# A change to a kernel

A Trainium2 kernel in raw Bass. Each change is traced through the code before it is run; then its result is given, and at the end why.

## The inputs

From the reference program:

~~~python
D_MODEL = 1024
BATCH = 1
SEQ = 1024
DEPTH = 1
DEC_BATCH = 8
DEC_SEQ = 4
PAST_LEN = 4096
PAGE_SIZE = 128
HEAD_DIM = 64
ATT_WIDTH = D_MODEL // 2
ATT_HEADS = ATT_WIDTH // HEAD_DIM
ATT_BRANCHES = ((128, 1), (512, 4), (2048, 16))
ATT_WINDOW = max(w for w, _ in ATT_BRANCHES)
ATT_SCALE = HEAD_DIM ** -0.5
HGRN_WIDTH = D_MODEL // 2
HGRN_DK = 128
HGRN_DV = 128
HGRN_HEADS = HGRN_WIDTH // HGRN_DK
HGRN_CHUNK = 64
MIX_WIDTH = ATT_WIDTH + HGRN_WIDTH
IN_SPLITS = (ATT_WIDTH, ATT_WIDTH, ATT_WIDTH, HGRN_WIDTH, HGRN_WIDTH, HGRN_WIDTH, HGRN_WIDTH)
IN_COLS = sum(IN_SPLITS)
N_KEYS = 128
N_EXPERTS = N_KEYS * N_KEYS
PEER_HEADS = 8
PEER_DKEY = 256
PEER_TOPK = 16
PEER_BLOCK = 128
EPS = 1e-6
kernel_name = "hybrid_dilated_attn_hgrn2_peer_step"
_drawn_inputs = setup_inputs
def setup_inputs(seed: int = 0) -> dict:
    key = jax.random.key(seed)
    ks = jax.random.split(key, 20)
    f32 = jnp.float32
    win_buf = min(ATT_WINDOW, PAST_LEN)
    nrm = lambda k, shape, s: jax.random.normal(k, shape, f32) * s
    return {
        "x_prompt": nrm(ks[0], (BATCH, SEQ, D_MODEL), 1.0),
        "x_sample": nrm(ks[1], (DEC_BATCH, DEC_SEQ, D_MODEL), 1.0),
        "cache_k_win": nrm(ks[2], (DEPTH, DEC_BATCH, win_buf, ATT_HEADS, HEAD_DIM), 1.0),
        "cache_v_win": nrm(ks[3], (DEPTH, DEC_BATCH, win_buf, ATT_HEADS, HEAD_DIM), 1.0),
        "state_hgrn": nrm(ks[4], (DEPTH, DEC_BATCH, HGRN_HEADS, HGRN_DK, HGRN_DV), 0.5),
        "norm1_w": 1.0 + nrm(ks[5], (DEPTH, D_MODEL), 0.02),
        "w_in": nrm(ks[6], (DEPTH, D_MODEL, IN_COLS), D_MODEL ** -0.5),
        "hgrn_norm_w": 1.0 + nrm(ks[7], (DEPTH, HGRN_DV), 0.02),
        "hgrn_lb_logits": nrm(ks[8], (DEPTH + 1, HGRN_WIDTH), 0.1),
        "w_out": nrm(ks[9], (DEPTH, MIX_WIDTH, D_MODEL), MIX_WIDTH ** -0.5),
        "norm2_w": 1.0 + nrm(ks[10], (DEPTH, D_MODEL), 0.02),
        "peer_wq": nrm(ks[11], (DEPTH, D_MODEL, PEER_HEADS * PEER_DKEY), D_MODEL ** -0.5),
        "peer_sub_keys": nrm(ks[12], (DEPTH, PEER_HEADS, 2, N_KEYS, PEER_DKEY // 2), (PEER_DKEY // 2) ** -0.5),
        "peer_u": nrm(ks[13], (DEPTH, N_EXPERTS, D_MODEL), D_MODEL ** -0.5),
        "peer_v": nrm(ks[14], (DEPTH, N_EXPERTS, D_MODEL), 0.5),
        "norm_f_w": 1.0 + nrm(ks[15], (D_MODEL,), 0.02),
    }
def setup_inputs(seed=0):
    import zlib
    import numpy as np
    out = dict(_drawn_inputs(seed))
    spreads = {}
    factors = {}
    for name, (base, spread) in spreads.items():
        noise = np.random.default_rng([zlib.crc32(name.encode()), seed]).standard_normal(out[name].shape)
        drawn = base * np.exp(spread * noise) if base else spread * noise
        out[name] = __import__('jax').numpy.asarray(drawn.astype(out[name].dtype))
    for name, factor in factors.items():
        out[name] = (out[name] * factor).astype(out[name].dtype)
    return out
~~~

## The kernel

This version passes the check below. Parts that the changes do not touch are left out, as marked.

~~~python
from contextlib import ExitStack
import concourse.bass as bass
from concourse import mybir
F32 = mybir.dt.float32
F16 = mybir.dt.float16
I32 = mybir.dt.int32
U32 = mybir.dt.uint32
ALU = mybir.AluOpType
ACT = mybir.ActivationFunctionType
AX = mybir.AxisListType
P = 128
D = 1024
# ... lines 13 to 15 left out
NS = SB * ST
T = SEQ + NS
TT = SEQ // P
# ... lines 19 to 25 left out
PH, PK, TOPK = 8, 128, 16
LOWEST = -3.0e38
# ... lines 28 to 40 left out
ROWS = 2 * P
TD = T - ROWS
# ... lines 43 to 55 left out
SHIFT = (NB - ST) // 4
# ... lines 57 to 60 left out
def load_expert(sp, x, slots, e, k, loaded):
    v, acts, gates = slots
    sp.dma_start(v[:, k, :], x["experts"][e * PK:(e + 1) * PK, D:2 * D]).then_inc(loaded[k], 16)
    sp.dma_start(acts[:, k, :], x["acts"][e]).then_inc(loaded[k], 16)
    sp.dma_start(gates[:, k, :], x["gates"][e]).then_inc(loaded[k], 16)
def shift_window(sp, x, n, windows_shifted):
    name, b, quarter = ("k", "v")[n % 2], n // 8, n // 2 % 4
    at0, at1 = quarter * SHIFT, (quarter + 1) * SHIFT
    sp.dma_start(x[f"{name}_win_sample"][b, at0:at1, :],
                 x[f"cache_{name}"][b, at0 + ST:at1 + ST, :]).then_inc(windows_shifted, 16)
SHIFTS_IN, SHIFTS_ATTEND = 12, 36
class Rows:
    def __init__(self, nc, c, m, x, half, name):
        sem = lambda n: c.enter_context(nc.semaphore(f"{name}_{n}"))
        self.half, self.table = half, x["experts"]
        self.slots, self.sums, self.row = m["row_slots"], m["row_sums"], m["x_row"]
        self.index, self.weight = m["row_index"], m["row_weight"]
# ... lines 78 to 87 left out
    def dot(self, dve, k):
# ... lines 89 to 94 left out
        dve.tensor_tensor_reduce(self.slots[:, s, 0:D], self.slots[:, s, 0:D], self.row, 1.0, 0.0,
                                 ALU.mult, ALU.add, self.dots[:, s:s + 1]).then_inc(self.dot_ready, 1)
    def scale(self, act, k):
# ... lines 98 to 103 left out
        act.activation(self.scaled[:, s:s + 1], self.acts[:, s:s + 1], ACT.Copy,
                       scale=self.weight[:, self.half, k:k + 1]).then_inc(self.scale_ready, 1)
    def add(self, dve, k):
# ... lines 107 to 111 left out
        dve.scalar_tensor_tensor(out=total, in0=self.slots[:, s, D:2 * D], scalar=self.scaled[:, s:s + 1], in1=total,
                                 op0=ALU.mult, op1=ALU.add).then_inc(self.row_added, 1)
# ... lines 114 to 155 left out
def project_in(nc, x, m, kv_out, windows_shifted):
    psum, xn, feat, at = m["psum"], m["xn"], m["feat"], m["at"]
    parts = xn.bitcast(F16).rearrange("p c (k t) -> p c k t", k=2)
    with ExitStack() as c:
# ... lines 160 to 190 left out
        def _(sp):
# ... lines 192 to 207 left out
        def _(pool):
# ... lines 209 to 213 left out
            pool.iota(m["io16"].bitcast(I32), pattern=[[1, 16]], base=0, channel_multiplier=0).then_inc(consts_ready, 1)
            pool.memset(m["eps"], EPS).then_inc(consts_ready, 1)
            pool.wait_ge(consts_ready, 5)
            pool.tensor_copy(m["io16"], m["io16"].bitcast(I32)).then_inc(consts_ready, 1)
            pool.wait_ge(consts_ready, 6)
        @block.scalar
        def _(act):
# ... lines 221 to 234 left out
            for q in range(DC):
                act.wait_ge(x_scaled, q + 1)
                act.copy(parts[:, q, 0, :], sq[:, q % 2, :]).then_inc(x_hi_ready, 1)
# ... lines 238 to 245 left out
        def _(pe):
# ... lines 247 to 271 left out
            for i in range(2):
                for p in range(2):
                    pe.wait_ge(w_lo_ready, (5 + i) * 2 + p + 1)
                    n0 = (2 * i + p) * 9
                    for t in range(9):
                        rows = P if t < TT else NS
                        pe.wait_ge(tile_free, n0 + t + 1)
                        for q in range(DC):
                            for w_part, x_part in PRODUCTS:
                                last = pe.matmul(psum[0:rows, 6 + (n0 + t) % 2, 0:256],
                                                 parts[:, q, x_part, t * P:t * P + rows], w_parts[:, p, w_part, q, :],
# ... lines 283 to 288 left out
        def _(dve):
# ... lines 290 to 299 left out
            def x_low_part(q):
                dve.wait_ge(x_hi_ready, q + 1)
                dve.tensor_tensor(parts[:, q, 1, :], sq[:, q % 2, :], parts[:, q, 0, :],
# ... lines 303 to 340 left out
def attend_prompt(nc, x, m, kv_out, windows_shifted):
    psum, at, arena = m["psum"], m["at"], m["arena"]
    with ExitStack() as c:
# ... lines 344 to 355 left out
        assert word <= WORDS
# ... lines 357 to 370 left out
        PAIRS = 2
        BLOCKS = PAIRS * 2 * TT
        TILES = PAIRS * TT
        tile = [n // 2 % TT for n in range(BLOCKS)]
        pieces = [1 if i < 4 else 2 for i in tile]
        before = [sum(pieces[:n]) for n in range(BLOCKS + 1)]
        PIECES = before[-1]
        SPARE = 4
        @block.sync
        def _(sp):
# ... lines 381 to 386 left out
        def _(pool):
# ... lines 388 to 393 left out
        def _(pe):
            with pe.Fori(0, H // 2 // PAIRS) as turns:
                def scores(n):
                    pair, half, i = n // (2 * TT), n % 2, tile[n]
                    r = slice(64 * half, 64 * half + 64)
# ... lines 399 to 410 left out
                def turn(n):
                    i = tile[n]
                    pe.wait_ge(exp_ready, turns * BLOCKS + n + 1)
                    for b in range(pieces[n]):
                        pe.wait_ge(piece_copied, turns * PIECES + before[n] + b + SPARE - 1)
                        for k in range(4 * b, min(i + 1, 4 * b + 4)):
                            last = pe.transpose(psum[:, 4 + (before[n] + b) % 2, (k % 4) * P:(k % 4 + 1) * P],
                                                probs[:, n % 2, k * P:(k + 1) * P], m["ident"])
                        last.then_inc(piece_ready, 1)
                def values(n):
                    pair, half, i = n // (2 * TT), n % 2, tile[n]
                    pe.wait_ge(piece_copied, turns * PIECES + before[n + 1] + SPARE)
                    pe.sem_inc(settled["pe"], 1)
                    pe.wait_ge(out_copied, turns * TILES + n // 2 + 1)
                    pe.sem_inc(settled["pe"], 1)
                    for k in range(i + 1):
                        last = pe.matmul(psum[:, 6 + n // 2 % 2, 64 * half:64 * half + 64],
                                         turned[:, n % 2, k * P:(k + 1) * P],
                                         arena[:, bass.ds(V0 + k * 512 + turns * (PAIRS * P) + pair * P + 64 * half, 64)],
                                         start=k == 0, stop=k == i)
                    last.then_inc(values_ready, 1)
                def turn_out(t):
                    pe.wait_ge(out_scaled, turns * TILES + t + 1)
# ... lines 434 to 444 left out
                turn_out(TILES - 1)
        @block.vector
        def _(dve):
            dve.sem_inc(scores_read, 2)
            dve.wait_ge(bias_loaded, 16)
            with dve.Fori(0, H // 2 // PAIRS) as turns:
                def add_bias(n):
# ... lines 452 to 454 left out
                    dve.wait_ge(piece_copied, turns * PIECES + SPARE + (before[n - 1] if n else -pieces[-1]))
                    dve.sem_inc(settled["dve"], 1)
                    scores = psum[:, 2 * (n % 2):2 * (n % 2) + 2, :].rearrange("p a b -> p (a b)")
                    dve.tensor_tensor_reduce(probs[:, n % 2, 0:width], scores[:, 0:width],
                                             bias[:, SEQ - width:SEQ], 1.0, LOWEST, ALU.add, ALU.max,
# ... lines 460 to 463 left out
                def scale_out(t):
# ... lines 465 to 468 left out
                    dve.tensor_tensor(out_tok[:, t % 2, :].rearrange("p (h d) -> p h d", h=2),
                                      psum[:, 6 + t % 2, 0:P].rearrange("p (h d) -> p h d", h=2),
                                      inv[:, t % 2, :].unsqueeze(2).broadcast_to([P, 2, 64]),
# ... lines 472 to 476 left out
                scale_out(TILES - 1)
        @block.scalar
        def _(act):
# ... lines 480 to 482 left out
            with act.Fori(0, H // 2 // PAIRS) as turns:
# ... lines 484 to 489 left out
                def copy_pieces(n):
# ... lines 491 to 493 left out
                    for b in range(pieces[n]):
                        s, e = 512 * b, min(width, 512 * b + 512)
                        act.wait_ge(piece_ready, turns * PIECES + before[n] + b + 1)
                        act.copy(turned[:, n % 2, s:e],
                                 psum[:, 4 + (before[n] + b) % 2, 0:e - s]).then_inc(piece_copied, 1)
                def copy_out(t):
                    pair, i = divmod(t, TT)
                    act.wait_ge(out_turned, turns * TILES + t + 1)
# ... lines 502 to 511 left out
                copy_out(TILES - 2)
                copy_out(TILES - 1)
def hgrn(nc, x, m, windows_shifted):
    psum, at, feat, mix, hi = m["psum"], m["at"], m["feat"], m["mix"], m["hi"]
    GT = 4 * T
    with ExitStack() as c:
# ... lines 518 to 531 left out
        assert word <= WORDS, word
# ... lines 533 to 556 left out
        def _(sp):
# ... lines 558 to 568 left out
        def _(act):
# ... lines 570 to 591 left out
        def _(pe):
# ... lines 593 to 603 left out
            def pairs_and_updates(t):
                tok = slice(t * P, (t + 1) * P)
# ... lines 606 to 611 left out
                for j in range(4):
                    if t >= 1:
                        pe.wait_ge(update_read, G * (4 * t + j - 3))
                    rows = slice(CH * j, CH * j + CH)
# ... lines 616 to 638 left out
            tok = slice(SEQ, T)
# ... lines 640 to 656 left out
            for n in range(2 * G):
                g, half = divmod(n, 2)
# ... lines 659 to 662 left out
                last = pe.matmul(psum[:, 4 + n % 4, :].rearrange("p (b v) -> p b v", b=4),
                                 k_tok[0:NS, TT, g * P:(g + 1) * P],
                                 hi_only[:, 4 * half:4 * half + 4, g * P:(g + 1) * P], start=True, stop=True)
# ... lines 666 to 682 left out
        def _(dve):
# ... lines 684 to 687 left out
            for g in range(G):
                dve.tensor_tensor(eq[:, g, 0:SEQ].rearrange("p (n c) -> p n c", c=CH), chunks[:, g],
                                  chunks[:, g, :, mid:mid + 1].broadcast_to([P, NCH, CH]), ALU.subtract)
                dve.tensor_tensor(eq[:, g, SEQ:T].rearrange("p (n c) -> p n c", c=ST), chunks_s[:, g],
                                  chunks_s[:, g, :, mid_s:mid_s + 1].broadcast_to([P, SB, ST]), ALU.subtract)
# ... lines 693 to 697 left out
            dve.tensor_tensor(carry[:, :, 1:NCH], ends[:, :, 0:NCH - 1], chunks[:, :, 1:NCH, mid], ALU.add)
# ... lines 699 to 714 left out
            for t in range(TT):
# ... lines 716 to 718 left out
                dve.tensor_tensor(masked, psum[:, 2, :].rearrange("p (g t) -> p g t", g=G),
                                  causal.unsqueeze(1).broadcast_to([P, G, P]), ALU.mult).then_inc(masked_ready, 1)
                for j in range(4):
# ... lines 722 to 726 left out
                    for g in range(G):
                        dve.scalar_tensor_tensor(out=sum_state[:, (n + 1) % 2, g, :], in0=sum_state[:, n % 2, g, :],
                                                 scalar=carry[:, g, n:n + 1], in1=psum[:, 4 + j, g * P:(g + 1) * P],
                                                 op0=ALU.mult, op1=ALU.add).then_inc(update_read, 1)
# ... lines 731 to 739 left out
            dve.tensor_tensor(masked[0:NS, :, 0:NS], psum[0:NS, 2, 0:P].rearrange("p (g t) -> p g t", g=G),
                              causal_s[0:NS].unsqueeze(1).broadcast_to([NS, G, NS]), ALU.mult).then_inc(masked_ready, 1)
            dve.tensor_tensor(state_s, state_s, carry_s[:, 0].unsqueeze(3).broadcast_to([P, G, SB, P]), ALU.mult)
# ... lines 743 to 748 left out
            for n in range(2 * G):
                g, half = divmod(n, 2)
                dve.wait_ge(update_ready, NCH + n + 1)
                dve.tensor_tensor(state_s[:, g, 4 * half:4 * half + 4, :], state_s[:, g, 4 * half:4 * half + 4, :],
                                  psum[:, 4 + n % 4, :].rearrange("p (b v) -> p b v", b=4),
                                  ALU.add).then_inc(update_read, 1)
            dve.drain()
            dve.tensor_tensor(state_s, state_s, carry_s[:, 1].unsqueeze(3).broadcast_to([P, G, SB, P]), ALU.mult)
            dve.drain().then_inc(step_dve, 1)
            dve.tensor_tensor(eq, mix[:, 4:8, :], mix[:, 4:8, :], ALU.mult)
            for g in range(G):
                dve.tensor_copy(masked[:, g, :], m["ident"][:, 32 * g:32 * g + 1].broadcast_to([P, P]))
# ... lines 761 to 764 left out
            dve.tensor_scalar(mean.rearrange("p (k n) -> p k n", k=NSL), psum[:, 4:4 + NSL, 0:SL], 1.0 / DK, EPS,
                              ALU.mult, ALU.add)
# ... lines 767 to 775 left out
def attend_sample(nc, x, m):
# ... lines 777 to 779 left out
    with ExitStack() as c:
# ... lines 781 to 792 left out
        assert word + 4 * NKEY + KT * 512 <= WORDS
# ... lines 794 to 798 left out
        assert word <= F0 + 8 * T
# ... lines 800 to 818 left out
        def _(sp):
# ... lines 820 to 842 left out
        def _(pool):
# ... lines 844 to 846 left out
        def _(pe):
            def scores(b):
                rows = slice(32 * (b % ROUND), 32 * (b % ROUND) + 32)
# ... lines 850 to 891 left out
        def _(dve):
            dve.wait_ge(zeroed, 1)
            for h in range(H):
                r = slice(64 * (h % 2), 64 * (h % 2) + 64)
# ... lines 896 to 904 left out
            dve.tensor_tensor(lbt[:, 3, :], lbt[:, 1, :], lbt[:, 2, :], ALU.add)
# ... lines 906 to 910 left out
            dve.tensor_scalar(lbt[:, 6, :], lbt[:, 5, :], -1.0, 1.0, ALU.mult, ALU.add)
            dve.drain()
            dve.wait_ge(decay_act, 2)
            for g in range(G):
                dve.tensor_scalar(f[:, g, :], f[:, g, :], lbt[:, 6, g:g + 1], lbt[:, 5, g:g + 1], ALU.mult, ALU.add)
            dve.drain()
            dve.tensor_scalar(k, f, -1.0, 1.0, ALU.mult, ALU.add)
            dve.drain().then_inc(decay_dve, 1)
            def sum_decays():
                dve.wait_ge(decay_act, 3)
                for g in range(G):
                    dve.tensor_tensor_scan(f[:, g, :], resets, f[:, g, :], 0.0, ALU.mult, ALU.add)
                dve.drain()
            def add_bias(r):
                dve.wait_ge(keys_used, ROUND * r + ROUND)
                scores = psum[:, 2 * r:2 * r + 2, :].rearrange("p a b -> p (a b)")
                dve.tensor_tensor_reduce(probs[:, r, :], scores[:, 0:NCOL], bias[:, r, :], 1.0, LOWEST,
                                         ALU.add, ALU.max, top[:, r, :])
# ... lines 929 to 936 left out
            def write_out(r):
# ... lines 938 to 942 left out
                new = slice(SEQ + ROUND * ST * r, SEQ + ROUND * ST * (r + 1))
                for h in range(H):
                    rows, q = slice(64 * (h % 2), 64 * (h % 2) + 64), h // 2
# ... lines 946 to 957 left out
        def _(act):
# ... lines 959 to 982 left out
def project_out(nc, x, m):
# ... lines 984 to 986 left out
    HALVES = 2 * PH
    def tile_of(part, rows_part, t, b):
# ... lines 989 to 991 left out
        return part[:, 4 * b:4 * b + 4, (t - 2) * P:(t - 2) * P + cols]
    with ExitStack() as c:
# ... lines 994 to 1010 left out
        assert word <= XD0 and DC * T + DC * D + 2 * D >= 9 * HALVES * PK
# ... lines 1012 to 1035 left out
        def _(sp):
# ... lines 1037 to 1062 left out
            with sp.Fori(1, PH) as i:
# ... lines 1064 to 1067 left out
            store_scores(PH - 1)
            for p in range(2):
                sp.wait_ge(h_stored[p], 16 * (5 - p))
            sp.wait_ge(stored, 16 * PH)
            sp.wait_ge(row_stored, 32)
        @block.gpsimd
        def _(pool):
# ... lines 1075 to 1077 left out
        def _(pe):
# ... lines 1079 to 1104 left out
            def product(i, p):
                pe.wait_ge(wq_lo_ready, i * 2 + p + 1)
                pe.wait_ge(query_copied, i * 2 + p + 1)
                for q in range(DC):
                    for w, xs, rows_xs in ((wq_hi, x_hi, x_hi_rows), (wq_hi, x_lo, x_lo_rows), (wq_lo, x_hi, x_hi_rows)):
                        first = q == 0 and w is wq_hi and xs is x_hi
                        end = q == DC - 1 and w is wq_lo
                        pe.matmul(psum[:, 3 * (p % 2), 0:ROWS], w[:, p % 2, q, :], rows_xs[:, q, :], start=first, stop=end)
                        for s in range(2):
                            last = pe.matmul(psum[:, 3 * (p % 2) + 1 + s, 0:SLD], w[:, p % 2, q, :],
                                             xs[:, q, s * SLD:(s + 1) * SLD], start=first, stop=end)
# ... lines 1116 to 1131 left out
            with pe.Fori(0, PH - 1) as i:
# ... lines 1133 to 1135 left out
            product(PH - 1, 1)
            score(PH - 1, 0)
            score(PH - 1, 1)
        @block.vector
        def _(dve):
# ... lines 1141 to 1150 left out
            for t in range(9):
# ... lines 1152 to 1156 left out
                dve.tensor_tensor(h_tile[0:rows, t % 2, :], x_tile[0:rows, t % 2, :],
                                  psum[0:rows, 2 * (t % 2):2 * (t % 2) + 2, :].rearrange("p a b -> p (a b)"),
                                  ALU.add).then_inc(added, 1)
# ... lines 1160 to 1199 left out
            with dve.Fori(0, PH - 1) as i:
                for p in range(2):
                    copies(i, p, True)
            for p in range(2):
                copies(PH - 1, p, False)
        @block.scalar
        def _(act):
# ... lines 1207 to 1214 left out
                for b in range(2):
                    last = act.copy(tile_of(x_hi, x_hi_rows, t, b),
                                    psum[:, 4 + 2 * (t % 2) + b, :].rearrange("p (a b) -> p a b", a=4)[:, :, 0:rows])
                last.then_inc(hi_ready, 1)
                act.drain()
            with act.Fori(0, PH) as i:
                for p in range(2):
                    act.wait_ge(wq_loaded[p], i * 16 + 16)
# ... lines 1223 to 1248 stand in the diff
    psum, at = m["psum"], m["at"]
    x_hi, x_lo = m["x_hi"], m["x_lo"]
    UNITS, TICKS = gate_units(), tick_steps()
    units_at = lambda n: [u for u in UNITS if u["step"] == n]
    before_tile = {u["tile"]: u["group"] for u in reversed(UNITS)}
    after_tile = {u["tile"]: u["group"] + u["groups"] for u in UNITS}
    order = {tile: j for j, tile in enumerate([TT] + list(range(2, TT)))}
    STORES = 4
    with ExitStack() as c:
        sem = lambda n: c.enter_context(nc.semaphore(n))
        word = 0
        gates = at(word, PK, P); word += PK * P
        top_in = at(word, 2 * PH, PK); one_hot0 = at(word, P, 16); word += 2048
        sums = at(word, PH, 256); one_hot1 = at(word, P, 16); word += 2048
        val = at(word, 16, 16); word += 256
        idx = at(word, 16, 16).bitcast(U32); word += 256
        idx_f = at(word, 16, 16); word += 256
        best = at(word, PH, 16); word += P
        best_i = at(word, P).bitcast(U32); word += P
        parts_i = at(word, 2, P).bitcast(U32); word += 2 * P
        parts = at(word, 2, P); word += 2 * P
        picks = at(word, 3, P); word += 3 * P
        gate = at(word, PH, 16); word += P
        den = at(word, 2, PH); word += 2 * PH
# ... lines 1273 to 1281 left out
        acts = at(word, 2, TD); word += 2 * TD
        assert word <= XD0, word
# ... lines 1284 to 1298 left out
        picks_turned = sem("picks_turned")
# ... lines 1300 to 1304 left out
        gates_copied = sem("gates_copied")
        gates_stored = sem("gates_stored")
        sums_cleared = sem("row_sums_cleared")
        block = c.enter_context(nc.Block())
        @block.sync
        def _(sp):
            def load_u(e):
                sp.dma_start(u[:, e % 2, :], x["u_feat"][e]).then_inc(u_loaded[e % 2], 16)
            def load_scores(j):
# ... lines 1314 to 1328 stand in the diff
            sp.dma_start(rows_of.row, x["normed"][0]).then_inc(rows_of.row_loaded, 16)
            for n in range(PK):
                if n + 2 < PK:
                    sp.wait_ge(lo_ready, n + 1)
                    load_u(n + 2)
                for j in range(1, len(TILES)):
                    if n == TOP_STEPS[j - 1][-1]:
# ... lines 1336 to 1346 stand in the diff
                    k = n - (PK - 4)
                    for i in range(2):
                        if k == 0:
                            sp.wait_ge(acts_stored[i], 16 * ((PK - 4) // 2))
                    load_expert(sp, x, slots, k, k, expert_loaded)
            for i in range(2):
                sp.wait_ge(acts_stored[i], 16 * (PK // 2))
        @block.gpsimd
        def _(pool):
# ... lines 1356 to 1360 left out
            def first_hots(unit):
                if unit["before"] > 0:
                    pool.wait_ge(gates_ready, unit["before"])
                pool.wait_ge(picks_copied, order[unit["tile"]] + 1)
                for i in range(4 * unit["groups"]):
                    token = unit["token"] + i
                    last = pool.tensor_scalar(hots[:, unit["buffer"], i, 0, :], iota, turned[:, 0, token:token + 1], None,
                                              ALU.is_equal)
# ... lines 1369 to 1371 left out
            for n in range(PK):
                for unit in units_at(n + 1):
# ... lines 1374 to 1382 left out
        def _(pe):
# ... lines 1384 to 1397 left out
            def turn_picks(tile):
                rows = NS if tile == TT else P
                pe.wait_ge(picks_ready, order[tile] + 1)
                if before_tile[tile] > 0:
                    pe.wait_ge(gates_copied, before_tile[tile])
                for k in range(3):
                    last = pe.transpose(psum[:, 6, k * P:k * P + rows], picks[0:rows, k, :],
                                        m["ident"][0:rows, 0:rows])
                last.then_inc(picks_turned, 1)
            def gate_group(unit, j):
                g = unit["group"] + j
                pe.wait_ge(low_hots_ready, g + 1)
                pe.wait_ge(first_hots_ready, g + 1)
                if g >= 2:
                    pe.wait_ge(gates_copied, g - 1)
                pe.wait_ge(picks_copied, order[unit["tile"]] + 1)
                for i in range(4):
                    row = hots[:, unit["buffer"], 4 * j + i]
# ... lines 1416 to 1419 left out
            for n in range(PK):
                def between(q):
                    for tile, turn_at in zip(TILES, TURN_STEPS):
                        if turn_at == n and q == 1:
                            turn_picks(tile)
                    for unit in units_at(n):
                        if 5 <= q < 5 + unit["groups"]:
# ... lines 1427 to 1429 left out
        def _(dve):
            def low_part(n):
                p = n % 2
                dve.wait_ge(hi_ready, n + 1)
                dve.scalar_tensor_tensor(out=flat(u_lo[:, p]), in0=u[:, p, :], scalar=W_SCALE,
                                         in1=flat(u_hi[:, p]), op0=ALU.mult, op1=ALU.subtract).then_inc(lo_ready, 1)
            def pieces(j):
                tile = TILES[j]
# ... lines 1438 to 1450 stand in the diff
                        dve.max(best[r, i, first:first + 8], sums[r, i, :])
                    dve.drain()
                def sum_places(first):
# ... lines 1454 to 1472 stand in the diff
                                      both[:, :, 0, :].unsqueeze(3).broadcast_to([rows, PH, 16, 16]),
# ... lines 1474 to 1515 stand in the diff
                    share = den[r, 1, :].unsqueeze(2).broadcast_to([rows, PH, 16])
                    if tile < 2:
                        dve.tensor_tensor(m["row_weight"][:, tile, :].rearrange("p (h k) -> p h k", h=PH), gate, share,
                                          ALU.mult)
                        dve.scalar_tensor_tensor(out=picks[:, 2, :], in0=picks[:, 0, :], scalar=float(PK),
                                                 in1=picks[:, 1, :], op0=ALU.mult, op1=ALU.add)
                        dve.drain()
                        dve.tensor_copy(m["row_index"][:, tile, :], picks[:, 2, :])
                        dve.drain().then_inc(rows_picked, 1)
# ... lines 1525 to 1532 stand in the diff
                dve.wait_ge(picks_turned, order[tile] + 1)
                if before_tile[tile] > 0:
                    dve.wait_ge(first_hots_ready, before_tile[tile])
                    dve.wait_ge(low_hots_ready, before_tile[tile])
                dve.tensor_copy(turned[:, 0:3, r], psum[:, 6, 0:3 * P].rearrange("p (k t) -> p k t", k=3)[:, :, r])
                dve.drain()
                dve.tensor_copy(gate_hi16[:, r], turned[:, 2, r])
# ... lines 1540 to 1550 left out
            def hot_unit(unit):
                if unit["before"] > 0:
                    dve.wait_ge(gates_ready, unit["before"])
                for i in range(4 * unit["groups"]):
                    token = unit["token"] + i
                    last = dve.tensor_scalar(hots[:, unit["buffer"], i, 1, :], iota, turned[:, 1, token:token + 1],
                                             turned[:, 3, token:token + 1], ALU.is_equal, ALU.mult)
# ... lines 1558 to 1562 left out
            for n in range(PK):
                if n + 1 < PK:
                    low_part(n + 1)
                for tile, turn_at in zip(TILES, TURN_STEPS):
                    if turn_at == n:
                        copy_picks(tile)
                for unit in units_at(n + 1):
                    hot_unit(unit)
                for k in (TICKS[n - 1] if n else []):
                    rows_of.add(dve, k)
                for j in range(len(TILES)):
                    for at_step, piece in zip(TOP_STEPS[j], pieces(j)):
# ... lines 1575 to 1578 left out
            for k in TICKS[PK - 1]:
                rows_of.add(dve, k)
            dve.wait_ge(rows_of.row_added, P)
        @block.scalar
        def _(act):
# ... lines 1584 to 1588 left out
            def low_hots(unit):
                act.wait_ge(picks_copied, order[unit["tile"]] + 1)
                for i in range(4 * unit["groups"]):
                    token = unit["token"] + i
                    if i % 4 == 0:
                        act.wait_ge(hots_ready, unit["group"] + i // 4 + 1)
                    last = act.activation(hots[:, unit["buffer"], i, 2, :], hots[:, unit["buffer"], i, 1, :], ACT.Copy,
                                          scale=turned[:, 4, token:token + 1])
                    if i % 4 == 3:
                        last.then_inc(low_hots_ready, 1)
            def copy_gates(unit):
                for j in range(unit["groups"]):
                    g, token = unit["group"] + j, unit["token"] + 4 * j
                    act.wait_ge(gates_ready, g + 1)
                    if token == 0 and g > 0:
# ... lines 1604 to 1609 stand in the diff
                    high_part(n + 1)
                for unit in units_at(n + 1):
                    low_hots(unit)
                for unit in units_at(n):
                    copy_gates(unit)
                act.wait_ge(u_done, n + 1)
                if n >= 2:
                    act.wait_ge(acts_stored[n % 2], 16 * (n // 2))
# ... lines 1618 to 1620 left out
                for j in range(len(TILES)):
                    if TOP_STEPS[j][EXP_PIECE] == n:
                        rows = NS if TILES[j] == TT else P
# ... lines 1624 to 1627 left out
def expert_outputs(nc, x, m, windows_shifted, loaded):
    psum, at = m["psum"], m["at"]
    GROUPS = PK // PER
    with ExitStack() as c:
        sem = lambda n: c.enter_context(nc.semaphore(n))
        v, acts, gates = slots = expert_slots(at)
        h_tile = at(0, 9, D)
        word = PER * (D + 2 * TD)
        assert 9 * D <= word
        y_sum = at(word, DC, TD); word += DC * TD
        prod = at(word, 2, TD); word += 2 * TD
# ... lines 1639 to 1647 left out
        h_hi, h_lo = halves(2 * PER, TD), halves(2 * PER, TD)
        v_hi, v_lo = halves(2 * PER, D), halves(2 * PER, D)
        junk = at(word, D); word += D
        assert word <= DOT0, word
# ... lines 1652 to 1669 left out
        def _(sp):
# ... lines 1671 to 1686 left out
        def _(pool):
# ... lines 1688 to 1691 left out
        def _(pe):
# ... lines 1693 to 1708 left out
            for t in range(2, 9):
                rows = P if t < TT else NS
                at0 = (t - 2) * P
                if t >= 4:
                    pe.wait_ge(summed, t - 1)
                for q in range(DC):
                    last = pe.transpose(psum[0:rows, 2 * (t % 2) + q // 4, (q % 4) * P:(q % 4 + 1) * P],
                                        y_sum[:, q, at0:at0 + rows], m["ident"])
                last.then_inc(turned, 1)
        @block.vector
        def _(dve):
            def multiply(e):
# ... lines 1721 to 1724 left out
                dve.scalar_tensor_tensor(out=prod[:, e % 2, :], in0=acts[:, k, :], scalar=H_SCALE,
                                         in1=gates[:, k, :], op0=ALU.mult, op1=ALU.mult).then_inc(prod_ready, 1)
# ... lines 1727 to 1736 left out
            def add_chunk(n):
# ... lines 1738 to 1740 left out
                dve.tensor_tensor(y, y, psum[:, b:b + 2, 0:SLD], ALU.add).then_inc(chunk_added, 1)
# ... lines 1742 to 1745 left out
            for g in range(GROUPS):
                for k in range(PER):
# ... lines 1748 to 1751 left out
                    if tick >= 1:
                        rows_of.add(dve, tick - 1)
# ... lines 1754 to 1758 left out
            rows_of.add(dve, P - 1)
# ... lines 1760 to 1769 left out
            for t in range(9):
# ... lines 1771 to 1773 left out
                if t < 2:
                    dve.tensor_tensor(y_tile[:, t, :], m["row_sums"][:, t, :], h_tile[:, t, :], ALU.add).then_inc(summed, 1)
                else:
                    dve.wait_ge(turned, t - 1)
                    dve.scalar_tensor_tensor(out=y_tile[0:rows, t % 4, :],
                                             in0=psum[0:rows, 2 * (t % 2):2 * (t % 2) + 2, :].rearrange("p a b -> p (a b)"),
                                             scalar=1.0 / H_SCALE, in1=h_tile[0:rows, t, :],
                                             op0=ALU.mult, op1=ALU.add).then_inc(summed, 1)
# ... lines 1782 to 1785 left out
        def _(act):
# ... lines 1787 to 1813 left out
def key_positions():
    import numpy as np
    far = np.arange(0, NB - NRECENT).reshape(-1, 16)[:, :ST].reshape(-1)
    assert len(far) == NSPARSE
    return np.concatenate([far, np.arange(NB - NRECENT, NB)])
def sample_bias():
# ... lines 1820 to 1826 left out
    rows = np.concatenate([np.broadcast_to(cached, (SB, ST, NKEY)), new.reshape(SB, ST, NS)], 2)
    rows = np.broadcast_to(rows[:, None], (SB, H, ST, NCOL)).reshape(2, P, NCOL)
    return rows.transpose(1, 0, 2).astype(np.float32)
def hgrn_constants():
# ... lines 1831 to 1835 left out
    return {
        "resets": np.broadcast_to(resets, (P, T)).astype(np.float32),
        "causal": same(slice(0, P)).astype(np.float32),
        "causal_s": same(slice(SEQ, T)).astype(np.float32),
        "only": (np.arange(NS)[:, None] // ST == np.arange(SB)[None, :]).astype(np.float32),
    }
def kernel(**inputs):
# ... lines 1843 to 1853 left out
    arrays = {
# ... lines 1855 to 1865 left out
        "norm2": np.broadcast_to(a["norm2_w"][0], (P, D)),
        "norm_f": np.broadcast_to(a["norm_f_w"], (P, D)),
        "wq": a["peer_wq"][0].reshape(DC, P, 2 * PH, P).transpose(2, 1, 0, 3),
        "sub_keys": a["peer_sub_keys"][0].reshape(2 * PH, PK, P).transpose(2, 0, 1),
# ... lines 1870 to 1886 left out
    scratch = {"h": (T, D), "scores": (P, 9, 2 * PH * PK), "acts": (PK, P, TD), "gates": (PK, P, TD),
# ... lines 1888 to 1907 left out
~~~

## The check

Each version is built for the chip and then run in the instruction-level simulator with its race detector on. The run must end, and the outputs must be finite and agree with the reference within bounds. A version can fail by a data race, a semaphore race, a deadlock, NaN or inf, wrong values, a read of memory that it has not written, or a refusal by the build. The simulator fills memory that was never written with NaN and refuses most reads of bytes that still belong to an earlier tile.

## Change 1, to the kernel above

~~~diff
--- before.py
+++ after.py
@@ -1223,26 +1223,32 @@
                     act.sem_inc(settled["act"], 1)
                     act.wait_ge(query_copied, i * 2 + p + 1)
                     act.mul(wq_hi[:, p], wq[:, p], W_SCALE).then_inc(wq_hi_ready, 1)
+TILES = [0, TT] + list(range(2, TT)) + [1]
+PIECES = 23
+EXP_PIECE = 15
+def piece_steps():
+    spread = lambda first, counts: [first + i for i, n in enumerate(counts) for _ in range(n)]
+    calm = [2, 1, 1, 2, 1, 1, 2, 1, 1, 2, 1, 1, 2, 3, 2]
+    found = [spread(0, [3] * 7 + [2]), spread(9, [3] * 7 + [2]), spread(18, [2, 3, 2, 2, 2, 3, 3, 3, 3])]
+    found += [spread(w - 1, calm) for w in (28, 44, 60, 76, 92)]
+    found.append(spread(108, [2, 1, 1, 2, 1, 1, 2, 1, 1, 2, 1, 1, 2, 2, 3]))
+    assert all(len(f) == PIECES for f in found)
+    return found
+TOP_STEPS = piece_steps()
+TURN_STEPS = [None, 18] + [w + 14 for w in (12, 28, 44, 60, 76, 92)] + [None]
 def gate_units():
-    units, group, at_unit = [], 0, 0
-    for tile, first in [(TT, 26)] + [(t, 16 * t + 1) for t in range(2, TT)]:
-        rows = NS if tile == TT else P
-        for u, token in enumerate(range(0, rows, 12)):
-            groups = min(12, rows - token) // 4
-            before = units[-2]["group"] + units[-2]["groups"] if at_unit >= 2 else 0
-            units.append({"tile": tile, "step": first + u, "token": token, "group": group, "groups": groups,
-                          "buffer": at_unit % 2, "before": before, "last": token + 4 * groups == rows})
-            group += groups
-            at_unit += 1
+    units, group = [], 0
+    for tile, first in [(TT, 20)] + [(t, 16 * t - 4) for t in range(2, TT)]:
+        rows, token, step = NS if tile == TT else P, 0, first
+        while token < rows:
+            groups = min((3, 3, 2)[(step - first) % 3], (rows - token) // 4)
+            before = units[-2]["group"] + units[-2]["groups"] if len(units) >= 2 else 0
+            units.append({"tile": tile, "step": step, "token": token, "group": group, "groups": groups,
+                          "buffer": len(units) % 2, "before": before, "last": token + 4 * groups == rows})
+            group, token, step = group + groups, token + 4 * groups, step + 1
     return units
-TILES = [0, 1, TT] + list(range(2, TT))
-TOP_STEPS = [[0, 1, 1, 2, 2, 3, 3, 4, 5, 5, 6, 7], [8, 9, 9, 10, 10, 11, 11, 12, 13, 13, 14, 15],
-             [16, 16, 17, 17, 18, 18, 19, 20, 20, 21, 22, 23], [24, 25, 25, 26, 26, 27, 27, 28, 28, 29, 30, 30]] +\
-            [[16 * b + s for s in (0, 1, 2, 3, 4, 5, 6, 7, 8, 9, 10, 11)] for b in range(2, 7)]
-EXP_PIECE = 8
-TURN_STEPS = [None, None, 24, 31] + [16 * b + 13 for b in range(2, 7)]
 def tick_steps():
-    steps = [n for n in range(16, 112)] + [n // 2 for n in range(224, 256)]
+    steps = [n for n in range(9, 119)] + [n // 2 for n in range(238, 256)]
     assert len(steps) == P
     return [[k for k, at in enumerate(steps) if at == n] for n in range(PK)]
 def expert_inputs(nc, x, m, expert_loaded):
@@ -1314,15 +1320,6 @@
                 if j >= 1:
                     sp.wait_ge(top_used, j)
                 sp.dma_start(top_in, x["scores"][:, TILES[j]]).then_inc(top_loaded, 16)
-            def store_gates(tile, part):
-                if tile == TT:
-                    sp.dma_start(x["gates"][:, :, TD - NS:TD].rearrange("a p n -> p a n"), gates[:, :, 0:NS])\
-                      .then_inc(gates_stored, 16)
-                else:
-                    at0 = (tile - 2) * P
-                    some = slice(part * PK // STORES, (part + 1) * PK // STORES)
-                    sp.dma_start(x["gates"][some, :, at0:at0 + P].rearrange("a p n -> p a n"), gates[:, some, :])\
-                      .then_inc(gates_stored, 16)
             load_u(0)
             load_u(1)
             load_scores(0)
@@ -1336,11 +1333,6 @@
                         load_scores(j)
                 sp.wait_ge(gelu_done, n + 1)
                 sp.dma_start(x["acts"][n], acts[:, n % 2, :]).then_inc(acts_stored[n % 2], 16)
-                for unit in units_at(n):
-                    if unit["last"]:
-                        sp.wait_ge(gates_copied, after_tile[unit["tile"]])
-                        for part in range(1 if unit["tile"] == TT else STORES):
-                            store_gates(unit["tile"], part)
                 if n == PK - 4:
                     sp.wait_ge(gates_stored, 16 * (1 + 6 * STORES))
                 if n >= PK - 4:
@@ -1438,13 +1430,17 @@
                 rows = NS if tile == TT else P
                 r = slice(0, rows)
                 where = best_i.rearrange("p (h k) -> p h k", h=PH)
-                def key_greatest(first):
-                    for i in range(2 * PH):
+                def key_greatest(first, half):
+                    for i in range(half * PH, half * PH + PH):
                         dve.max(val[r, i, first:first + 8], top_in[r, i, :])
                     dve.drain()
-                def key_places(first):
-                    for i in range(2 * PH):
+                def key_places(first, half):
+                    for i in range(half * PH, half * PH + PH):
                         dve.max_index(idx[r, i, first:first + 8], val[r, i, first:first + 8], top_in[r, i, :])
+                    dve.drain()
+                def strike_keys(half):
+                    for i in range(half * PH, half * PH + PH):
+                        dve.match_replace(top_in[r, i, :], val[r, i, 0:8], top_in[r, i, :], LOWEST)
                     dve.drain()
                 def sum_greatest(first):
                     for i in range(PH):
@@ -1454,19 +1450,13 @@
                     for i in range(PH):
                         dve.max_index(where[r, i, first:first + 8], best[r, i, first:first + 8], sums[r, i, :])
                     dve.drain()
+                def strike_sums():
+                    for i in range(PH):
+                        dve.match_replace(sums[r, i, :], best[r, i, 0:8], sums[r, i, :], LOWEST)
+                    dve.drain()
                 def first_eight():
                     dve.wait_ge(top_loaded, 16 * j + 16)
-                    key_greatest(0)
-                def first_places():
-                    key_places(0)
-                def strike_first():
-                    for i in range(2 * PH):
-                        dve.match_replace(top_in[r, i, :], val[r, i, 0:8], top_in[r, i, :], LOWEST)
-                    dve.drain()
-                def next_eight():
-                    key_greatest(8)
-                def next_places():
-                    key_places(8)
+                    key_greatest(0, 0)
                 def add_pairs():
                     both = val[r].rearrange("p (h f) k -> p h f k", f=2)
                     dve.tensor_tensor(sums[r].rearrange("p h (a b) -> p h a b", a=16),
@@ -1474,42 +1464,35 @@
                                       both[:, :, 1, :].unsqueeze(2).broadcast_to([rows, PH, 16, 16]), ALU.add)
                     dve.tensor_copy(idx_f[r], idx[r])
                     dve.drain()
-                def sums_first():
-                    sum_greatest(0)
-                    sum_places(0)
-                def sums_next():
-                    for i in range(PH):
-                        dve.match_replace(sums[r, i, :], best[r, i, 0:8], sums[r, i, :], LOWEST)
-                    dve.drain()
-                    sum_greatest(8)
-                def places_to_parts():
-                    sum_places(8)
+                def last_places():
                     dve.tensor_tensor(gate[r], best[r], best[r, :, 0:1].broadcast_to([rows, PH, 16]),
                                       ALU.subtract).then_inc(gate_ready, 1)
+                    sum_places(8)
+                def places_to_parts():
                     dve.tensor_scalar(parts_i[r, 0, :], best_i[r], 4, None, ALU.logical_shift_right)
                     dve.tensor_scalar(parts_i[r, 1, :], best_i[r], 15, None, ALU.bitwise_and)
                     dve.drain()
                     dve.tensor_copy(parts[r], parts_i[r])
                     dve.drain()
-                def one_hots():
-                    for k, hot in enumerate((one_hot0, one_hot1)):
-                        dve.tensor_tensor(hot[r], parts[r, k, :].unsqueeze(2).broadcast_to([rows, P, 16]),
-                                          m["io16"][r].unsqueeze(1).broadcast_to([rows, P, 16]), ALU.is_equal)
+                def one_hot(k):
+                    hot = (one_hot0, one_hot1)[k]
+                    dve.tensor_tensor(hot[r], parts[r, k, :].unsqueeze(2).broadcast_to([rows, P, 16]),
+                                      m["io16"][r].unsqueeze(1).broadcast_to([rows, P, 16]), ALU.is_equal)
                     dve.drain()
-                def select_indices():
+                def select_indices(k):
                     index = idx_f[r].rearrange("p (h f) k -> p h f k", f=2)
-                    for k, hot in enumerate((one_hot0, one_hot1)):
-                        o = hot[r].rearrange("p (h k) j -> p h k j", h=PH)
-                        dve.tensor_tensor(o, o, index[:, :, k, :].unsqueeze(2).broadcast_to([rows, PH, 16, 16]),
-                                          ALU.mult)
+                    o = (one_hot0, one_hot1)[k][r].rearrange("p (h k) j -> p h k j", h=PH)
+                    dve.tensor_tensor(o, o, index[:, :, k, :].unsqueeze(2).broadcast_to([rows, PH, 16, 16]), ALU.mult)
+                    dve.drain()
+                def first_parts():
+                    if order.get(tile, 0) >= 1:
+                        dve.wait_ge(picks_turned, order[tile])
+                    dve.tensor_reduce(picks[r, 0, :], one_hot0[r], AX.X, ALU.add)
                     dve.drain()
                 def picks_and_gates():
                     dve.wait_ge(exp_done, j + 1)
                     dve.tensor_reduce(den[r, 0, :], gate[r], AX.X, ALU.add)
-                    if order.get(tile, 0) >= 1:
-                        dve.wait_ge(picks_turned, order[tile])
-                    for k, hot in enumerate((one_hot0, one_hot1)):
-                        dve.tensor_reduce(picks[r, k, :], hot[r], AX.X, ALU.add)
+                    dve.tensor_reduce(picks[r, 1, :], one_hot1[r], AX.X, ALU.add)
                     dve.drain().then_inc(top_used, 1)
                     dve.reciprocal(den[r, 1, :], den[r, 0, :])
                     dve.drain()
@@ -1525,8 +1508,12 @@
                     else:
                         dve.tensor_tensor(picks[r, 2, :].rearrange("p (h k) -> p h k", h=PH), gate[r], share, ALU.mult)
                         dve.drain().then_inc(picks_ready, 1)
-                return (first_eight, first_places, strike_first, next_eight, next_places, add_pairs, sums_first,
-                        sums_next, places_to_parts, one_hots, select_indices, picks_and_gates)
+                return (first_eight, lambda: key_greatest(0, 1), lambda: key_places(0, 0), lambda: key_places(0, 1),
+                        lambda: strike_keys(0), lambda: strike_keys(1), lambda: key_greatest(8, 0),
+                        lambda: key_greatest(8, 1), lambda: key_places(8, 0), lambda: key_places(8, 1), add_pairs,
+                        lambda: sum_greatest(0), lambda: sum_places(0), strike_sums, lambda: sum_greatest(8),
+                        last_places, places_to_parts, lambda: one_hot(0), lambda: one_hot(1),
+                        lambda: select_indices(0), lambda: select_indices(1), first_parts, picks_and_gates)
             def copy_picks(tile):
                 rows = NS if tile == TT else P
                 r = slice(0, rows)
@@ -1604,6 +1591,19 @@
                         act.wait_ge(gates_stored, 16 * (1 + STORES * (order[unit["tile"]] - 1)))
                     act.copy(gates[:, :, token:token + 4].rearrange("p a t -> p t a"),
                              psum[:, 6 + g % 2, :].rearrange("p (t a) -> p t a", t=4)).then_inc(gates_copied, 1)
+                if unit["last"]:
+                    act.wait_ge(gates_copied, after_tile[unit["tile"]])
+                    for part in range(1 if unit["tile"] == TT else STORES):
+                        store_gates(unit["tile"], part)
+            def store_gates(tile, part):
+                if tile == TT:
+                    act.dma_start(x["gates"][:, :, TD - NS:TD].rearrange("a p n -> p a n"), gates[:, :, 0:NS])\
+                      .then_inc(gates_stored, 16)
+                else:
+                    at0 = (tile - 2) * P
+                    some = slice(part * PK // STORES, (part + 1) * PK // STORES)
+                    act.dma_start(x["gates"][some, :, at0:at0 + P].rearrange("a p n -> p a n"), gates[:, some, :])\
+                      .then_inc(gates_stored, 16)
             high_part(0)
             for n in range(PK):
                 if n + 1 < PK:
~~~

### Trace

1. Hunks in order.
 - Module level: `TILES` becomes 0, 8 (TT), 2 to 7, 1. `PIECES` is new; `EXP_PIECE`, `TOP_STEPS`, `TURN_STEPS`, `gate_units` and `tick_steps` are replaced.
 - SP: the old `store_gates` and its calls are removed.
 - DVE: the twelve pieces become 23. They touch `top_in`, `val`, `idx`, `sums`, `best`, `one_hot0`, `one_hot1`, `picks`, `gate`, and the semaphores `gate_ready`, `picks_turned`, `exp_done`, `top_used`, `picks_ready`.
 - ACT: `store_gates` now issues from this queue, after a wait on `gates_copied`, and increments `gates_stored`.

2. Tables by hand.
 - Tile 0: steps 0 to 7 (7*3+2 = 23). Tile TT: steps 9 to 16.
 - Tile 2: `spread(18, [2, 3, 2, 2, 2, 3, 3, 3, 3])` has nine counts, sum 23, steps 18 to 26. Running totals are 2, 5, 7, 9, 11, 14, 17, 20, 23, so pieces 20, 21 and 22 are at step 26.
 - `calm` has 15 counts, sum 23. With `w - 1` for 28, 44, 60, 76, 92, tiles 3 to 7 take 27-41, 43-57, 59-73, 75-89, 91-105.
 - Tile 1: 108 to 122, sum 23. Each length passes the `PIECES` assertion.
 - `TURN_STEPS`: None, 18, then 26, 42, 58, 74, 90, 106, then None; nine entries against nine tiles.

3. Does each turn come after its tile's last piece? Tile TT: 16 against 18. Tile 3: 41 against 42. Tile 7: 105 against 106. Tile 2: 26 against 26, a tie, so the order inside one step decides.

4. DVE inside step n, as printed: `low_part(n + 1)`, then `if turn_at == n: copy_picks(tile)`, then `hot_unit`, then `rows_of.add`, then the loop over `zip(TOP_STEPS[j], pieces(j))`. The guard of that last loop is among the left-out lines. Pieces at step 0 exist and n starts at 0, so a guard running pieces one step early would skip them. The pieces of step 26 therefore cannot run before step 26, and their loop stands after `copy_picks` in the same stream.

5. What does `copy_picks(2)` need? `order` is {8: 0, 2: 1, 3: 2, ...}. It executes `dve.wait_ge(picks_turned, order[tile] + 1)`, that is 2. PE increments `picks_turned` only at the end of `turn_picks`: once for TT at step 18, once for tile 2 at step 26, `q == 1`.
 That second `turn_picks` starts with `pe.wait_ge(picks_ready, order[tile] + 1)`, again 2.

6. Who raises `picks_ready` to 2? The printed increment is in `picks_and_gates`, `dve.drain().then_inc(picks_ready, 1)`, in the branch for tiles not below 2. Tile 0 takes the `rows_picked` branch, so it adds nothing. TT gives 1 at step 16. Tile 2 gives 2 in piece 22, at step 26. That piece is behind `copy_picks(2)` on DVE.
 The loop is DVE waiting for `picks_turned` 2, PE waiting for `picks_ready` 2, and the increment sitting later on DVE. No schedule avoids it, because each engine executes its own stream's waits in order.

7. Could the run stop earlier for another reason? Step 7 on SP: `load_scores(1)` waits `top_used >= 1`, given by tile 0's piece 22 on DVE step 7. DVE at step 7 needs u up to 8, requested at SP step 6. No cycle. Likewise TT's scores wait for step 7 and are used at 9, and tile 2's are asked for at step 16 and used at 18.

8. TT's turn: DVE step 18 `copy_picks` waits 1, PE at 18 waits `picks_ready` 1 from step 16. Units for TT: first 20, 8 groups as 3, 3, 2 at steps 20, 21, 22. `hot_unit` starts at DVE step 19, after the copy at 18. The longest unit uses q 5 to 7, as PE's `5 <= q < 5 + unit["groups"]` allows with eight q values.

9. Does the exp handshake survive? `EXP_PIECE` 15 is `last_places`, which increments `gate_ready` after `best` was written and drained by `sum_greatest(8)`. `sum_places(8)` then reads `best` and writes `best_i`, not `gate`. `picks_and_gates` waits `exp_done` j+1 before it reads `gate`. For tile 0 piece 15 is at step 5, piece 22 at step 7, and ACT reaches step 5 first. Sound.

10. Aliases. `one_hot0` overlays `top_in`: `one_hot(0)` is piece 17, after the last `key_places(8, 1)`, piece 9. `one_hot1` overlays `sums`: piece 18 follows `last_places`. `top_used` comes after both reductions and a drain, so the next load into `top_in` is ordered.

11. `picks[r, 0, :]` is now written in `first_parts`, which waits `picks_turned >= order[tile]` for tiles 3 to 7 and for tile 2 (1). Tile 1, now last, waits on nothing: `order.get(1, 0)` is 0. Does PE still read tile 7's picks? `copy_picks(7)` at DVE step 106 waits `picks_turned` 7, ahead of tile 1's pieces at 108, which closes it.

12. Gate stores on ACT: the wait `act.wait_ge(gates_copied, after_tile[...])` covers ACT's own copies before the DMA is issued, and the next tile's first copy waits for the full `gates_stored` total. SP's `16 * (1 + 6 * STORES)` equals 16*25, matching one TT store and six tiles of four. Tile 7's units run 108 to 119, before SP's wait at 124. `store_gates` is defined before the loop calls it.

13. Ticks: 110 steps from 9 to 118, plus 238//2 to 255//2, 18 more, total 128. Tile 0's rows are picked at step 7, before the first tick.

14. Weighing. Everything else inspected is ordered. The tie at step 26 for tile 2 is certain on every schedule: DVE and PE block each other. SP, ACT and Pool then run out of progress behind them. The forecast is a deadlock.

Verdict before the run: it deadlocks (chance of passing: 3 in 100).

### Result

The version deadlocked.

~~~text
DeadlockException: Deadlock detected!
simulate(): machine quiescent with 17 timeline(s) still parked — deadlock:
  core 0 I-18041: parked on SemWait { wait: SyncWait { sync_type: semaphore, id: 195, ant_name: Some("picks_turned"), wait_mode: sem_ge_imm, wait_value: Some(2), wait_reg: None }, receive_overhead_ns: 11 }
  core 0 I-21159: parked on SemWait { wait: SyncWait { sync_type: semaphore, id: 185, ant_name: Some("u_product_done"), wait_mode: sem_ge_imm, wait_value: Some(27), wait_reg: None }, receive_overhead_ns: 4 }
  core 0 I-6630: parked on SemWait { wait: SyncWait { sync_type: semaphore, id: 190, ant_name: Some("top_used"), wait_mode: sem_ge_imm, wait_value: Some(3), wait_reg: None }, receive_overhead_ns: 0 }
  core 0 I-7182: parked on SemWait { wait: SyncWait { sync_type: semaphore, id: 196, ant_name: Some("picks_copied"), wait_mode: sem_ge_imm, wait_value: Some(2), wait_reg: None }, receive_overhead_ns: 35 }
[cut]
~~~

## Trying a fix

Steps 5 and 6 found this: I-18041, parked on `picks_turned` 2, is DVE in `copy_picks(2)` at step 26, ahead of tile 2's piece 22. The waits for `top_used` 3 and `picks_copied` 2 depend on DVE passing it. The message is cut.

~~~diff
--- before.py
+++ after.py
@@ -1230,5 +1230,5 @@
     spread = lambda first, counts: [first + i for i, n in enumerate(counts) for _ in range(n)]
     calm = [2, 1, 1, 2, 1, 1, 2, 1, 1, 2, 1, 1, 2, 3, 2]
-    found = [spread(0, [3] * 7 + [2]), spread(9, [3] * 7 + [2]), spread(18, [2, 3, 2, 2, 2, 3, 3, 3, 3])]
+    found = [spread(0, [3] * 7 + [2]), spread(9, [3] * 7 + [2]), spread(18, [3] * 7 + [2])]
     found += [spread(w - 1, calm) for w in (28, 44, 60, 76, 92)]
     found.append(spread(108, [2, 1, 1, 2, 1, 1, 2, 1, 1, 2, 1, 1, 2, 2, 3]))
~~~

Tile 2's 23 pieces now fill steps 18 to 25, so `picks_ready` reaches 2 before both turns at step 26, and the units still begin at 28. Piece 15 moves to step 23, where ACT serves it before DVE's wait at 25, as for tile 0. Tile 3's scores are asked for at 25 and used at 27. A race or wait in left-out lines that the deadlock hid is the main risk; nothing printed shows one, so passing is likely. Chance of passing: 85 in 100.

The patched version passed the check.

The run confirms that moving tile 2's last piece ahead of its turn cures the deadlock and that no fault the check sees was hidden behind it; the patched version was not run on a chip. The patch adds no wait. It gives up only tile 2's looser spread: steps 18 and 20 to 22 carry three pieces instead of two. Setting tile 2's turn to 27 was another place, one step before its units at 28; it was not tried.

## Why change 1 failed

The rule is that an increment which another engine needs before it can answer a wait has to stand ahead of that wait in its own engine's stream. Within a DVE step `copy_picks(tile)` is written before the pieces, so a tile's turn needs a later step than its last piece. The old tables ended tile 2 at step 30 and turned it at 31.

The order of the waits on each engine comes from the code. The Trainium skill's page on debugging hangs lists unsatisfiable semaphore waits as a cause of hangs, so a chip would hang too (not run).

The trace in hindsight. Steps 3 to 6 decided it, and they hold. Recounts agree with the trace: 23 pieces over nine steps, `picks_ready` 1 at step 16, 128 ticks, tile 7's units at 108 to 119. Step 4 rested on the left-out guard of the piece loop and argued from the step 0 pieces; the park of DVE in `copy_picks(2)` agrees with it. The result shows that the run got past steps 7 and 8. The patched version keeps the lines of steps 9 to 13, and its pass leaves no fault the check could see there.

To carry over. When a hand-written schedule table is changed, compare each tile's last producing step with the step that consumes it, and where the two are equal read the order of the calls inside one step on every engine in the handshake.
